# A change to a kernel

A Trainium2 kernel in raw Bass. Each change is traced through the code before it is run; then its result is given, and at the end why.

## The inputs

From the reference program:

~~~python
D_MODEL = 1024
BATCH = 1
SEQ = 512
DEPTH = 2
HEAD_DIM = 64
MLA_HEADS = 6
MLA_NOPE = 64
MLA_ROPE = 32
MLA_V = 64
MLA_QK = MLA_NOPE + MLA_ROPE
Q_LORA = 256
KV_LORA = 128
SWA_HEADS = 6
SWA_KV_HEADS = 2
SWA_GROUP = SWA_HEADS // SWA_KV_HEADS
WINDOW = 128
SB_HEADS = 4
BLOCK = 128
NUM_BUCKETS = 32
MAX_DISTANCE = 128
D_FF = 2816
ROPE_THETA = 10000.0
EPS = 1e-6
MLA_WIDTH = MLA_HEADS * MLA_V
SWA_WIDTH = SWA_HEADS * HEAD_DIM
SB_WIDTH = SB_HEADS * HEAD_DIM
D_MIX = MLA_WIDTH + SWA_WIDTH + SB_WIDTH
IN_SIZES = (Q_LORA, KV_LORA, MLA_ROPE,
            SWA_HEADS * HEAD_DIM, SWA_KV_HEADS * HEAD_DIM, SWA_KV_HEADS * HEAD_DIM,
            3 * SB_HEADS * HEAD_DIM)
D_IN = Q_LORA + KV_LORA + MLA_ROPE + (SWA_HEADS + 2 * SWA_KV_HEADS) * HEAD_DIM + 3 * SB_HEADS * HEAD_DIM
GRID_W = 64
CTX_LEN = 256
D_MIX_2 = D_MODEL
ATT_W = D_MIX_2 // 2
N_HEADS = ATT_W // HEAD_DIM
N_KV_HEADS = 2
GQA_GROUP = N_HEADS // N_KV_HEADS
KV_W = N_KV_HEADS * HEAD_DIM
CONV_K = 31
def setup_inputs(seed=0):
    out = dict(first_inputs(seed))
    for name, value in second_inputs(seed + 1).items():
        if name != "x":
            out[name + "_2"] = value
    return out
def setup_inputs(seed=0):
    import zlib
    import numpy as np
    out = dict(_drawn_inputs(seed))
    spreads = {}
    factors = {'q_a_norm': 5.783,
     'mla_q_norm': 6.277,
     'mla_k_norm': 6.503,
     'swa_q_norm': 5.161,
     'swa_k_norm': 5.638,
     'sinks': 8.0,
     'ctx_2': 4.221,
     'b_ada_2': 5.412,
     'norm_g_2': 8.0,
     'attn_sink_2': 8.0,
     'conv_b_2': 8.0,
     'conv_ln_g_2': 8.0,
     'conv_ln_b_2': 8.0,
     'b_four_2': 8.0,
     'final_g_2': 2.735}
    for name, (base, spread) in spreads.items():
        noise = np.random.default_rng([zlib.crc32(name.encode()), seed]).standard_normal(out[name].shape)
        drawn = base * np.exp(spread * noise) if base else spread * noise
        out[name] = __import__('jax').numpy.asarray(drawn.astype(out[name].dtype))
    for name, factor in factors.items():
        out[name] = (out[name] * factor).astype(out[name].dtype)
    return out
~~~

## The kernel

This version passes the check below. Parts that the changes do not touch are left out, as marked.

~~~python
import numpy as np
import concourse.bass as bass
import concourse.mybir as mybir
from concourse.alu_op_type import AluOpType as ALU
ACT = mybir.ActivationFunctionType
F32 = mybir.dt.float32
F32R = mybir.dt.float32r
I32 = mybir.dt.int32
AX = mybir.AxisListType.X
P = 128
D = 1024
KC = D // P
S = 512
NB = S // P
DEPTH = 2
EPS = 1e-6
D_FF = 2816
FC = D_FF // P
HD = 64
QL, KVL, ROPE = 256, 128, 32
QK = 96
MLA_H, SWA_H, SWA_KV, SB_H = 6, 6, 2, 4
# ... lines 23 to 25 left out
CTX = 256
NCB = CTX // P
B2_H, B2_G = 8, 4
CONV_K = 31
NEG = -1e30
MOD_W, MOD_ADA = 2 * 72, 2 * 24
FIRST_W, FIRST_ADA = 26, 4
FIRST_PE_W = 6
# ... lines 34 to 51 left out
V2 = dict(ng=0, cw=8, cb=70, lg=72, lb=74, fb=76)
# ... lines 53 to 55 left out
CST_N = 1761 + 128
# ... lines 57 to 68 left out
class Queue:
    def __init__(self, prog, eng, name):
        self.prog, self.eng, self.done, self.seen = prog, eng, Counter(prog.nc, name), {}
        self.holder = prog.nc.alloc_semaphore(name + "_hold") if name == "sp_done" else None
    def need(self, *marks):
        for m in marks:
            if m is None:
                continue
            if isinstance(m, (list, tuple)):
                self.need(*m)
                continue
            c = m.counter
            old = self.seen.get(c)
            if old and old[1] == m.coef and old[0] >= m.const:
                continue
            if m.coef == 0 and m.const <= 0:
                continue
            self.seen[c] = (m.const, m.coef)
            self.eng.wait_ge(c.sem, m.const if m.coef == 0 else self.prog.reg * m.coef + m.const)
            if m.coef and self.holder:
                self.eng.sem_inc(self.holder, 1)
    def run(self, ins):
        ins.then_inc(self.done.sem, 1)
        self.done.const += 1
        return self.prog.mark(self.done)
    def load(self, counter, dst, src):
        self.eng.dma_start(dst, src).then_inc(counter.sem, 16)
        counter.const += 16
        return self.prog.mark(counter)
class Prog:
    def __init__(self, nc):
        self.nc, self.reg, self.marks = nc, None, []
# ... lines 101 to 103 left out
        self.sp = Queue(self, nc.sync, "sp_done")
# ... lines 105 to 107 left out
    def dma_counter(self, name):
        c = Counter(self.nc, name)
        self.counters.append(c)
        return c
    def mark(self, counter):
        m = Mark(counter)
        self.marks.append(m)
        return m
    def barrier(self):
        self.nc.multi_engine_barrier(self.engines)
        for q in self.queues:
            for o in self.queues:
                q.seen[o.done] = (o.done.const, 0)
# ... lines 121 to 129 left out
        self.marks = []
    def repeat(self, n, body):
        start = {c: c.const for c in self.counters}
        first = len(self.marks)
# ... lines 134 to 159 left out
def build(nc, A, out):
    g = Prog(nc)
    pe, act, dve, sp = g.pe, g.act, g.dve, g.sp
    PE, SC, VE, GP = nc.tensor, nc.scalar, nc.vector, nc.gpsimd
    def exp_ln_tables():
        SC.preload_act_table_set("natural_log_exp_and_others")
    def silu_tables():
        SC.preload_act_table_set("silu_and_others")
# ... lines 168 to 170 left out
    def carve(base, size, items):
        made, off = [], 0
        for name, shape, dt in items:
            made.append(nc.alloc_sbuf_tensor_at(name, list(shape), dt, offset=base + off))
            off += (int(np.prod(shape[1:])) * 4 + 31) // 32 * 32
        assert off <= size, (items[0][0], off, size)
        return made
    cst = sb("cst", [P, CST_N])
    cos1, sin1 = sb("cos1", [P, S]), sb("sin1", [P, S])
    bmod = sb("bmod", [P, MOD_W + MOD_ADA])
    mods = sb("mods", [P, FIRST_W + DEPTH * LAYER_W])
    mods_ada = sb("mods_ada", [P, MOD_ADA, 2])
    cvec = sb("cvec", [P, KC * 3])
    vec1 = sb("vec1", [P, V1_N])
    vec2 = [sb(f"vec2_{l}", [P, V2_N]) for l in range(DEPTH)]
    fin_g = sb("fin_g", [P, KC])
    sink_row = sb("sink_row", [P, SWA_H])
    sink2_row = sb("sink2_row", [P, DEPTH * B2_H])
    sink2_neg = sb("sink2_neg", [P, DEPTH * B2_H])
    mod = [sb(f"mod{i}", [P, 24]) for i in range(4)]
    gain = [sb(f"gain{i}", [P, KC]) for i in range(4)]
    upmask = sb("upmask", [P, P], I32)
    small = sb("small", [P, 96])
    x = sb("x", [P, KC, S])
    sq = [sb(f"sq{i}", [P, S]) for i in range(2)]
    tmp = [sb(f"tmp{i}", [P, S]) for i in range(2)]
# ... lines 197 to 199 left out
    KB = 1024
    r_xs, r_stage, r_ring, r_misc = base, base + 32 * KB, base + 40 * KB, base + 72 * KB
    r_arena = base + 88 * KB
# ... lines 203 to 207 left out
    ah, al, mstage = carve(r_misc, 16 * KB, [("ah", [P, 2, S], F32R), ("al", [P, 2, S], F32R),
                                             ("mstage", [P, 2, D], F32)])
    (hid,) = carve(r_arena, arena_size, [("hid", [P, FC, S], F32)])
    (wuq, wukv, cq, kpe, _, va, qs, ks, vt, qc, kc, bias) = carve(r_arena, arena_size, [
        ("wuq", [P, 2, MLA_H * QK], F32), ("wukv", [P, MLA_H * 128], F32), ("cq", [P, 3, S], F32),
        ("kpe", [P, S], F32), ("pad", [P, P], F32), ("va", [P, NB, MLA_H * HD], F32), ("qs", [P, SWA_G, S], F32), ("ks", [P, S], F32),
        ("vt", [P, NB, 384], F32), ("qc", [P, 2, S], F32), ("kc", [P, 2, S], F32),
        ("bias", [P, NB, SWA_H, P], F32)])
# ... lines 216 to 220 left out
    FIRST_SLOTS = 8
    mfirst, afirst = carve(r_arena, T5_AT, [("mfirst", [P, FIRST_SLOTS, D], F32),
                                            ("afirst", [P, FIRST_W - FIRST_PE_W, P], F32)])
    qf, kf, pr = carve(r_xs, 32 * KB, [("qf", [P, MLA_H, S], F32), ("kf", [P, MLA_H, S], F32),
                                       ("pr", [P, 3, S], F32)])
    ptr_, kpr, ones_wide = carve(r_misc, 16 * KB, [("pt", [P, 2, S], F32), ("kpr", [P, S], F32),
                                                   ("ones_wide", [P, S], F32)])
    (hctx, ch, cl, q2, k2, v2, ga, u2, gc, fu, gf, k2c, v2c, u2c, gcc, fuc, gfc, acc
     ) = carve(r_arena, arena_size, [
        ("hctx", [P, KC, CTX], F32), ("ch", [P, KC, CTX], F32R), ("cl", [P, KC, CTX], F32R),
        ("q2", [P, 4, S], F32), ("k2", [P, S], F32), ("v2", [P, NB, P], F32), ("ga", [P, 4, S], F32),
        ("u2", [P, 2, S], F32), ("gc", [P, 2, S], F32), ("fu", [P, 2, S], F32), ("gf", [P, 2, S], F32),
        ("k2c", [P, CTX], F32), ("v2c", [P, NCB, P], F32),
        ("u2c", [P, 2, CTX], F32), ("gcc", [P, 2, CTX], F32),
        ("fuc", [P, 2, CTX], F32), ("gfc", [P, 2, CTX], F32), ("acc", [P, 2, S], F32)])
    cn, sn, ab = carve(r_xs, 32 * KB, [("cn", [P, NB, S], F32), ("sn", [P, NB, S], F32),
                                       ("ab", [P, NB, 2, 256], F32)])
    accc, cnc, snc, w4 = carve(r_arena + 8 * KB, 16 * KB, [
        ("accc", [P, 2, CTX], F32), ("cnc", [P, NCB, CTX], F32),
        ("snc", [P, NCB, CTX], F32), ("w4", [P, 2, 256], F32)])
    ot2, q2c, gac = carve(r_misc, 16 * KB, [("ot2", [P, NB, 512], F32), ("q2c", [P, 4, CTX], F32),
                                            ("gac", [P, 4, CTX], F32)])
    pr2, pt2, otc = carve(r_xs, 32 * KB, [("pr2", [P, 3, 640], F32), ("pt2", [P, 2, 640], F32),
                                          ("otc", [P, NCB, 512], F32)])
    ps = [nc.alloc_psum_tensor(f"ps{i}", [P, 512], F32) for i in range(8)]
    free = [None] * 8
    def C(name, n=P, p0=0, p1=P):
        return cst[p0:p1, CST[name]:CST[name] + n]
# ... lines 249 to 254 stand in the diff
        n = units["n"]
        units["n"] += 1
        s, r = n % 2, n % 4
        sp.need(units["stage_free"][s])
        landed = sp.load(stage_in[s], stage[:, s, :], src)
        act.need(landed, units["ring_free"][r])
        high = act.run(SC.activation(wh[:, r, :], stage[:, s, :], ACT.Copy))
        dve.need(landed, high, units["ring_free"][r])
        low = dve.run(VE.tensor_tensor(wl[:, r, :], stage[:, s, :], wh[:, r, :].bitcast(F32), ALU.subtract))
        units["stage_free"][s] = [high, low]
        return (r, low)
    ready = []
    def product(dst, r, xhs, xls, n=KC, chunks=None):
        for k in range(n):
            if chunks:
                pe.need(chunks[k])
            a, b = wh[:, r, k * P:(k + 1) * P], wl[:, r, k * P:(k + 1) * P]
            PE.matmul(dst, a, xhs[:, k, :], start=(k == 0), stop=False)
            PE.matmul(dst, a, xls[:, k, :], start=False, stop=False)
            last = PE.matmul(dst, b, xhs[:, k, :], start=False, stop=(k == n - 1))
        return last
    mod_state = dict(n=0, free=[None, None], acc=[None] * 8)
    def chunk_sums(tile, sums):
        last = {}
# ... lines 279 to 326 left out
        return m, act.run(SC.activation(out_ap, out_ap, ACT.Exp, scale=-0.5))
    eps_col = small[:, 95:96]
    norm_state = dict(sq=[None, None], tmp=[None, None], rs=[None, None], act_sq={})
# ... lines 330 to 338 left out
    def sum_squares(src, n, bank, x_ready=None):
        for k in range(KC):
            square(k, src, n, x_ready)
            add_square(k, n, bank)
    def norm_scale(n, bank, slot=0):
        act.need(norm_state["rs"][slot])
        free[bank], r = rms_rstd(ps[bank][:, 0:n], D, rstd[slot][:, 0:n], norm_state["sum"])
        return r
    def modulate(src, n, gn, shift, H, L, vec_ready, operands_free, r, slot=0):
        rs, t_of, chunks = rstd[slot][:, 0:n], lambda k: tmp[k % 2][:, 0:n], []
        scaled, high = {}, {}
        dve.need(r, vec_ready, operands_free)
        act.need(vec_ready, operands_free)
        for k in range(KC + 1):
            if k < KC:
                dve.need(norm_state["tmp"][k % 2])
                scaled[k] = dve.run(VE.scalar_tensor_tensor(t_of(k), src[:, k, :], gn[:, k:k + 1], rs, ALU.mult,
                                                            ALU.mult))
                act.need(scaled[k])
                high[k] = act.run(SC.activation(H[:, k, :], t_of(k), ACT.Identity, bias=shift[:, k:k + 1]))
            if k:
                j = k - 1
                dve.need(high[j], scaled[j])
                l = dve.run(VE.scalar_tensor_tensor(L[:, j, :], t_of(j), shift[:, j:j + 1],
                                                    H[:, j, :].bitcast(F32), ALU.add, ALU.subtract))
                norm_state["tmp"][j % 2] = [high[j], l]
                chunks.append(l)
        norm_state["rs"][slot] = l
# ... lines 367 to 385 stand in the diff
    first = []
    while on_pe or on_dve:
        first += [(*p, False) for p in on_dve[:2]] + [(*p, True) for p in on_pe[:1]]
        on_dve, on_pe = on_dve[2:], on_pe[1:]
# ... lines 390 to 398 stand in the diff
    dve.need(all_in)
    posf, ang, fold, turns = tmp[1], sq[0], sq[1], rstd[0]
    TWO_PI_PARTS = (6.28125, 0.0019350051879882812, 3.0199159819567e-07)
    m = dve.run(VE.tensor_copy(posf[:, :], pos_i))
    dve.need(m)
    ang_m = dve.run(VE.tensor_scalar(ang[:, :], posf[:, :], C("freq", 1), None, ALU.mult))
    for quarter, table in ((0.0, sin1), (np.pi / 2, cos1)):
# ... lines 406 to 427 left out
    first = ps[6][:, 0:3 * (FIRST_PE_W + FIRST_ADA)].rearrange("p (t v) -> p t v", v=3)
    dve.run(VE.tensor_copy(mods[:, 0:FIRST_PE_W], first[:, 0:FIRST_PE_W, 0]))
    dve.run(VE.tensor_copy(mods_ada[:, 0:FIRST_ADA, :], first[:, FIRST_PE_W:, 1:3]))
    free[7] = dve.run(VE.tensor_copy(mods[:, FIRST_PE_W:FIRST_W], ps[7][:, 0:FIRST_W - FIRST_PE_W]))
    gp_in = nc.alloc_semaphore("gp_in")
    gp_done = nc.alloc_semaphore("gp_done")
    bias_stored = nc.alloc_semaphore("bias_stored")
    scratch = nc.dram_tensor("bias_scratch", [SWA_H, P, NB * P], F32, kind="Internal").ap()
# ... lines 436 to 440 left out
    GP.dma_start(relT[:, :], A["rel"][0:1, :].broadcast_to([P, N_BUCKETS * SWA_H])).then_inc(gp_in, 16)
    GP.dma_start(posrow[:, :], A["positions"][0:1, :].broadcast_to([P, S])).then_inc(gp_in, 16)
# ... lines 443 to 455 left out
    gp_run(GP.tensor_tensor(relD[:, SWA_H:], relT[:, SWA_H:], relT[:, :-SWA_H], ALU.subtract))
    n_row = t5n[:, :, :].rearrange("p b k -> p (b k)")
    for b, thr in enumerate(t5_thresholds(), start=1):
        gp_run(GP.tensor_scalar(t5clamp[:, :], n_row, float(thr), float(thr - 1), ALU.min, ALU.max))
        for h in range(SWA_H):
            d = b * SWA_H + h
# ... lines 462 to 465 left out
    for h in range(SWA_H):
        gp_run(GP.tensor_scalar(t5sum[:, h, :], t5sum[:, h, :], 1.0, relT[:, h:h + 1], ALU.mult, ALU.add))
        gp_run(GP.affine_select(out=t5sum[:, h, 0:P], in_=t5sum[:, h, 0:P], compare_op=ALU.is_ge, fill=NEG, base=0,
                                pattern=[[-1, P]], channel_multiplier=1))
# ... lines 470 to 475 stand in the diff
    g.barrier()
    sp.need(x_in)
    g.end_layer()
    norm_state.update(sq=[None, None], rs=[None, None], tmp=[None, None])
    free[6] = free[7] = None
    def u1(name, row):
        return A[name][bass.ds(row, 1)].rearrange("a p n -> (a p) n")
    def mod_part(dstL, n, src, bias0, need, half=False):
        dve.need(need)
        m = dve.run(VE.tensor_tensor(dstL, src, bmod[:, bass.ds(bias0, n)], ALU.add))
# ... lines 486 to 488 left out
        return m
    def make_mod(dstL, dstG, src, bias0, n, gains, need):
        m = mod_part(dstL[:, 0:n], n, src, bias0, need)
        dve.need(m)
# ... lines 493 to 505 stand in the diff
                    if last and c == 1:
                        ahead.append(prep(A["down"][bass.ds(down_row + part, 1)].rearrange("a p n -> (a p) n")))
                    else:
                        ahead.append(prep(A["gu"][bass.ds(unit_row + i * 4 + 2 * c + 2 + part, 1)]
                                          .rearrange("a p n -> (a p) n")))
                marks = []
                for part in range(2):
                    r, split = ready.pop(0)
                    bank = 2 * c + part
                    pe.need(split, free[bank])
                    first_unit = isinstance(i, int) and i == 0 and c == 0 and part == 0
                    m = pe.run(product(ps[bank][:, :], r, xh, xl, chunks=chunks if first_unit else None))
                    units["ring_free"][r] = m
                    marks.append(m)
# ... lines 520 to 531 left out
                m = dve.run(VE.tensor_tensor(hid[:, bass.ds(i * 2 + c, 1), :].rearrange("p a n -> p (a n)"),
                                             tmp[c][:, :], ps[2 * c + 1][:, :], ALU.mult))
                free[2 * c + 1] = tbuf[c] = m
            mm = mod_columns(round_w + 2 * round_a, sums)
            dve.need(mm)
            free[6] = dve.run(VE.tensor_copy(w_cols(w0 + i * round_w, round_w), ps[6][:, 0:round_w]))
            if round_a:
                free[6] = dve.run(VE.tensor_copy(
                    mods_ada[:, bass.ds(ada0 + i * round_a, round_a), :],
                    ps[6][:, round_w:round_w + 2 * round_a].rearrange("p (t v) -> p t v", v=2)))
            st["hidden"] = m
        g.repeat(FC // 2 - 1, up)
        up(FC // 2 - 1, last=True)
        norm_state["tmp"] = list(tbuf)
        norm_state["sq"] = [mod_state["acc"][0]] * 2
# ... lines 547 to 568 stand in the diff
                ins = PE.matmul(ps[m][:, :], b, ah[:, j, :], start=False, stop=last, skip_group_check=True)
                if last:
                    dn = done = pe.run(ins)
                    dve.need(dn, gate_ready)
                    free[m] = dve.run(VE.scalar_tensor_tensor(x[:, m, :], ps[m][:, :], gate[:, m:m + 1], x[:, m, :],
                                                              ALU.mult, ALU.add))
                    if m >= 2:
                        add_square(m - 2, S, 0)
                    square(m, x, S, free[m])
            m = done if last else pe.run(ins)
            split_free[j] = m
# ... lines 580 to 586 stand in the diff
            for u in range(4):
                down(i * 4 + 2 + u, u % 2, nxt=down_src(i * 4 + 4 + u))
        rounds = (FC - 2) // 4 - 1
# ... lines 590 to 595 stand in the diff
    def turn(dst_ap, bank, src_of, n, need):
        pe.need(free[bank], *need)
        for c in range(n):
            ins = PE.transpose(ps[bank][:, c * P:(c + 1) * P], src_of(c), C("ident"))
# ... lines 600 to 615 stand in the diff
        ssb = (6, 7)
        def in_a(t, _):
            if t + 2 < n_in:
                ready.append(prep(u1("win1", l * n_in + t + 2)))
            else:
                ready.append(prep(following.pop(0)))
            r, split = ready.pop(0)
            bank = t % 4
            pe.need(split, free[bank])
# ... lines 625 to 630 stand in the diff
            act.need(m)
            if t < 3:
                free[bank] = act.run(SC.activation(cq[:, t, :], psb[:, :], ACT.Copy))
            elif t == 3:
                free[bank] = act.run(SC.activation(kpe[HD:QK, :], psb[HD:QK, :], ACT.Copy))
            elif t < 8:
                act.need(sqf[s])
                T[t, "sq"] = act.run(SC.activation(sq[s][:, :], psb[:, :], ACT.Square))
            elif t in (8, 13, 14):
                act.need(tf[s])
                T[t, "v"] = act.run(SC.activation(tmp[s][:, :], psb[:, :], ACT.Copy))
                free[bank] = T[t, "v"]
            elif t < 11:
                free[bank] = act.run(SC.activation(qc[:, t - 9, :], psb[:, :], ACT.Copy, scale=HD ** -0.5))
            else:
                free[bank] = act.run(SC.activation(kc[:, t - 11, :], psb[:, :], ACT.Copy))
        def in_c(t, _):
            bank, s = t % 4, t % 2
            if 4 <= t < 8:
# ... lines 650 to 654 left out
                m1, rs = rms_rstd(ps[b][:, :], HD, rstd[s][:, :], m)
# ... lines 656 to 661 left out
            elif t in (8, 13, 14):
                b = 4 + s
                m = turn(None, b, lambda c: tmp[s][:, c * P:(c + 1) * P], NB, [T[t, "v"]])
                tf[s] = m
                col = {8: 0, 13: 128, 14: 256}[t]
                dve.need(m)
                free[b] = dve.run(VE.tensor_copy(vt[:, :, col:col + P],
                                                 ps[b][:, :].rearrange("p (b n) -> p b n", b=NB)))
        qgain, mqgain = small[:, 0:1], small[:, 1:2]
        dve.need(h_ready)
        dve.run(VE.tensor_scalar(qgain, vec1[:, V1["sq"]:V1["sq"] + 1], HD ** -0.5, None, ALU.mult))
        qg_m = dve.run(VE.tensor_scalar(mqgain, vec1[:, V1["mq"]:V1["mq"] + 1], QK ** -0.5, None, ALU.mult))
# ... lines 674 to 682 stand in the diff
            for c in range(n):
                act.need(sqf[c])
                a = act.run(SC.activation(sq[c][:, :], cq[:, c0 + c, :], ACT.Square))
                pe.need(a)
                m = sqf[c] = pe.run(PE.matmul(ps[b][:, :], C("ones"), sq[c][:, :], start=(c == 0), stop=(c == n - 1)))
            m1, rs = rms_rstd(ps[b][:, :], width, rstd[j][:, :], m)
            free[b] = m1
            dve.need(rs)
            for c in range(n):
                gc_ = vec1[:, V1[gcol] + c:V1[gcol] + c + 1]
                lat.append(dve.run(VE.scalar_tensor_tensor(cq[:, c0 + c, :], cq[:, c0 + c, :], gc_, rstd[j][:, :],
# ... lines 694 to 711 left out
        free[5], kr_ready = rotate(kr, ps[5], r_)
        items = [(kind, h) for h in range(MLA_H) for kind in ("q", "k")]
        W = {}
# ... lines 715 to 772 left out
        g.barrier()
        ss = small[:, 72:72 + 3 * NB]
        block_m, norm_m = {}, dict(junk=None, scaled=None)
        pbuf, ptbuf = [None] * 3, [None] * 2
# ... lines 777 to 784 left out
        W = {}
        def at_a(it, n):
            kind, h, b = it
            bank = n % 4
            L = (b + 1) * P
# ... lines 790 to 796 left out
        def at_b(it, n):
            kind, h, b = it
            bank, L, c = n % 4, (b + 1) * P, n % 16
# ... lines 800 to 814 left out
        def at_e(it, n):
            kind, h, b = it
            bank, L, s, c, j = n % 4, (b + 1) * P, n % 3, n % 16, h % 2
# ... lines 818 to 842 left out
        def at_c(it, n):
            kind, h, b = it
            L, s, t = (b + 1) * P, n % 3, n % 2
# ... lines 846 to 897 left out
        W = {}
# ... lines 899 to 994 left out
        g.barrier()
# ... lines 996 to 1010 left out
        norm_state.update(sq=[swt, swt], rs=[None, None], tmp=[norm_m["junk"]] * 2)
        for t in range(KC):
            nxt = u1("wout1", l * KC + t + 2) if t + 2 < KC else following.pop(0)
            ready.append(prep(nxt))
            r, split = ready.pop(0)
            bank = 2 + t % 4
            pe.need(split, free[bank])
            m = pe.run(product(ps[bank][:, :], r, xh, xl, chunks=None if t else y_chunks))
            units["ring_free"][r] = m
            dve.need(m)
            upd = free[bank] = dve.run(VE.scalar_tensor_tensor(x[:, t, :], ps[bank][:, :], gate[:, t:t + 1], x[:, t, :],
                                                               ALU.mult, ALU.add))
            square(t, x, S, upd)
            if t:
                add_square(t - 1, S, 7)
# ... lines 1026 to 1039 stand in the diff
        h = modulate(x, S, gain[0], mod[0], xh, xl, vr[0], None, None)
        ffn(unit0, l * 2 * FC, UP_W1, w_at, 0, mod[0][:, 16:24], b0 + 16, h,
            [u1("win1", l * n_in), u1("win1", l * n_in + 1)], later_mods)
        h = modulate(x, S, gain[1], mod[1], xh, xl, vr[1], norm_state["sum"], norm_scale(S, 0))
# ... lines 1044 to 1056 stand in the diff
            free[i] = None
        norm_state.update(sq=[None, None], rs=[None, None], tmp=[None, None])
        g.barrier()
        g.end_layer()
    block2(nc, g, A, out, locals())
def block2(nc, g, A, out, env):
    pe, act, dve, sp = g.pe, g.act, g.dve, g.sp
    PE, SC, VE = nc.tensor, nc.scalar, nc.vector
# ... lines 1065 to 1071 stand in the diff
    (cn, sn, cnc, snc, w4, acc, accc, ot2, otc, ab, pr2, pt2) = (
        env[k] for k in "cn sn cnc snc w4 acc accc ot2 otc ab pr2 pt2".split())
    (sq, tmp, rstd, small, mod, gain, fin_g, misc_in, out_done, square, add_square) = (
        env[k] for k in "sq tmp rstd small mod gain fin_g misc_in out_done square add_square".split())
    mods_ada = env["mods_ada"]
# ... lines 1077 to 1095 stand in the diff
                                  MOD_W + 24 * l, 24, env["vec2"][l][:, 0:8], None)
    dve.run(VE.tensor_scalar(env["sink2_neg"][:, :], env["sink2_row"][:, :], -1.0, None, ALU.mult))
    def layer2(l):
        with_ctx = l < DEPTH - 1
        vec2, modL, modC = env["vec2"][l], mod[l], mod[2 + l]
        sink2_row, sink2_neg = (env[k][:, l * B2_H:(l + 1) * B2_H] for k in ("sink2_row", "sink2_neg"))
        X = dict(n=S, nb=NB, H=xh, L=xl, q=q2, k=k2, v=v2, ga=ga, u=u2, gc=gc, fu=fu, gf=gf, acc=acc, ot=ot2,
                 cn=cn, sn=sn, res=x, gate=modL)
        Z = dict(n=CTX, nb=NCB, H=ch, L=cl, q=q2c, k=k2c, v=v2c, ga=gac, u=u2c, gc=gcc, fu=fuc, gf=gfc, acc=accc,
                 ot=otc, cn=cnc, sn=snc, res=hctx, gate=modC)
# ... lines 1106 to 1115 stand in the diff
            return (0, 1) if with_ctx or t in (4, 5) else (0,)
        SZ = (X, Z)
        def run_product(t, z, chunks=None):
            bank, r = 2 * z + t % 2, T["unit", t]
            pe.need(free[bank])
            T[t, z] = pe.run(product(ps[bank][:, 0:SZ[z]["n"]], r, SZ[z]["H"], SZ[z]["L"], chunks=chunks))
            if z == streams(t)[-1]:
                units["ring_free"][r] = T[t, z]
        def in_a(t, _):
            nxt = A["win2"][l * n_in + t + 2] if t + 2 < n_in else A["wout2"][l * KC + t + 2 - n_in]
            ready.append(prep(nxt))
            T["unit", t], split = ready.pop(0)
# ... lines 1128 to 1135 stand in the diff
                st = SZ[z]
                n = st["n"]
                bank = 2 * z + t % 2
                src = ps[bank][:, 0:n]
                act.need(T[t, z])
                if t < 4 or t == 4:
                    dst = st["q"][:, t, :] if t < 4 else st["k"][:, :]
                    T[t, z, "e"] = free[bank] = act.run(
                        SC.activation(dst, src, ACT.Copy, scale=HD ** -0.5 if t < 4 else 1.0))
                elif t == 5:
                    b_ = tmp[z][:, 0:n]
                    act.need(bufs["tmp"][z])
                    T[t, z, "e"] = free[bank] = act.run(SC.activation(b_, src, ACT.Copy))
# ... lines 1149 to 1154 left out
                    bufs["sq"][z] = st["u", t - 8] = dve.run(VE.scalar_tensor_tensor(st["u"][:, t - 8, :], sq[z][:, 0:n], 1.0,
                                                                    st["u"][:, t - 8, :], ALU.add, ALU.mult))
# ... lines 1157 to 1174 left out
                bufs["ctmp"][t % 2] = dve.run(VE.tensor_tensor(dst, dst, rstd[t % 2][:, :], ALU.add))
# ... lines 1176 to 1184 left out
        act_streams = (X, Z) if with_ctx else (X,)
        def conv_and_norm():
            for zi, st in enumerate(act_streams):
                n, u, ac = st["n"], st["u"], st["acc"]
                last = [None, None]
# ... lines 1190 to 1224 left out
                    st["ln", c] = dve.run(VE.scalar_tensor_tensor(ac[:, c, :], ac[:, c, :],
                                                                  vec2[:, V2["lg"] + c:V2["lg"] + c + 1],
                                                                  rstd[zi][:, 0:n], ALU.mult, ALU.mult))
# ... lines 1228 to 1239 left out
        g.barrier()
# ... lines 1241 to 1249 left out
        for zi, st in enumerate(act_streams):
            n, nb = st["n"], st["nb"]
# ... lines 1252 to 1285 left out
        g.barrier()
# ... lines 1287 to 1289 left out
        W, pbuf, ptbuf, smf = {}, [None] * 3, [None] * 2, [None] * 8
# ... lines 1291 to 1306 left out
        def at_b(it, n):
# ... lines 1308 to 1310 left out
            L, K = ps[bank][:, 0:nl], ps[bank + 1][:, 0:CTX]
# ... lines 1312 to 1357 left out
        def at_d(it, n):
# ... lines 1359 to 1361 left out
            vals = [v2[:, kb, r0:r0 + HD] for kb in lo] + [v2c[:, cb, r0:r0 + HD] for cb in range(NCB)]
# ... lines 1363 to 1367 left out
            ptbuf[t] = m
            dve.need(m, W[it, "r"])
            smf[c] = free[bank] = dve.run(VE.tensor_scalar(SZ[z]["ot"][:, b, h * HD:(h + 1) * HD], ps[bank][:, 0:HD],
                                                           scol(c, 7), None, ALU.mult))
            if n >= 4:
                beside(3)
# ... lines 1374 to 1417 stand in the diff
                ready.append(prep(A["wout2"][l * KC + t + 2]))
            elif l + 1 < DEPTH:
                ready.append(prep(A["win2"][(l + 1) * n_in + t + 2 - KC]))
            r, split = ready.pop(0)
# ... lines 1422 to 1429 stand in the diff
                                                             st["gate"][:, 16 + t:17 + t], st["res"][:, t, :],
                                                             ALU.mult, ALU.add))
                if st is X:
                    square(t, x, S, free[bank])
                    if t:
                        add_square(t - 1, S, 7)
        add_square(KC - 1, S, 7)
    for l in range(DEPTH):
        layer2(l)
    r = norm_scale(S, 7)
    dve.need(r)
    for k in range(KC):
        m = dve.run(VE.scalar_tensor_tensor(x[:, k, :], x[:, k, :], fin_g[:, k:k + 1], rstd[0][:, :],
# ... lines 1443 to 1446 left out
def constants():
# ... lines 1448 to 1494 left out
    cnc, snc = dft(CTX)
    return dict(cst=c, upmask=up, cos2=np.cos(a2).astype(f), sin2=np.sin(a2).astype(f), cn=cn, sn=sn, cnc=cnc, snc=snc)
def kernel(**inputs):
    import concourse.bacc as bacc
    from concourse.bass_utils import run_bass_kernel_spmd
    I = {k: np.asarray(v) for k, v in inputs.items()}
    def cols(v):
        return np.ascontiguousarray(v.reshape(-1, P).T)
    def unit(w, columns):
        return w[:, columns].reshape(KC, P, P).transpose(1, 0, 2).reshape(P, D)
    def unit_list(w):
        return w.reshape(KC, P, -1, P).transpose(2, 1, 0, 3).reshape(-1, P, D)
    def gate_up(w):
        t = unit_list(w)
        return np.stack([t[:FC], t[FC:]], 1).reshape(2 * FC, P, D)
    def pad_rows(v):
        return np.concatenate([v, np.zeros(P - v.shape[0], v.dtype)])[:, None]
    layers = range(DEPTH)
    a = constants()
    a["xT"] = np.ascontiguousarray(I["x"][0].T.reshape(KC, P, S).transpose(1, 0, 2))
    a["ctxT"] = np.ascontiguousarray(I["ctx_2"][0].T.reshape(KC, P, CTX).transpose(1, 0, 2))
    a["positions"] = np.ascontiguousarray(I["positions"])
    a["rel"] = np.ascontiguousarray(I["rel_bias"].reshape(1, -1))
# ... lines 1518 to 1528 stand in the diff
    a["w4"] = np.ascontiguousarray(I["w_four_2"].reshape(DEPTH, 2, P, 256).transpose(0, 2, 1, 3))
# ... lines 1530 to 1541 stand in the diff
    for name, v in a.items():
        v = np.ascontiguousarray(v)
        arrays["in_" + name] = v
        aps[name] = nc.dram_tensor("in_" + name, v.shape, mybir.dt.from_np(v.dtype), kind="ExternalInput").ap()
    out = nc.dram_tensor("out_0", (P, KC, S), F32, kind="ExternalOutput").ap()
# ... lines 1547 to 1549 left out
    return y.transpose(1, 0, 2).reshape(D, S).T.reshape(1, S, D)
~~~

## The check

Each version is built for the chip and then run in the instruction-level simulator with its race detector on. The run must end, and the outputs must be finite and agree with the reference within bounds. A version can fail by a data race, a semaphore race, a deadlock, NaN or inf, wrong values, a read of memory that it has not written, or a refusal by the build. The simulator fills memory that was never written with NaN and refuses most reads of bytes that still belong to an earlier tile.

## Change 1, to the kernel above

~~~diff
--- before.py
+++ after.py
@@ -249,6 +249,7 @@
     stage_in = [g.dma_counter(f"stage_in{i}") for i in range(2)]
     mod_in = [g.dma_counter(f"mod_in{i}") for i in range(FIRST_SLOTS)]
     misc_in = g.dma_counter("misc_in")
+    tables_in = g.dma_counter("tables_in")
     out_done = g.dma_counter("out_done")
     units = dict(n=0, stage_free=[None, None], ring_free=[None] * 4)
     def prep(src):
@@ -367,19 +368,13 @@
         return chunks
     def first_load(dst, src):
         return sp.load(misc_in, dst, src)
-    first_load(cvec[:, :], A["cvec"])
-    first_load(bmod[:, :], A["bmod"])
-    first_load(cst[:, :], A["cst"])
-    first_load(upmask[:, :], A["upmask"])
-    first_load(fin_g[:, :], A["final_g"])
+    cvec_in = sp.load(tables_in, cvec[:, :], A["cvec"])
     pos_i = tmp[0][:, :].bitcast(I32)
-    first_load(pos_i, A["positions"][0:1, :].broadcast_to([P, S]))
     m_eps = dve.run(VE.memset(eps_col, EPS))
-    all_in = g.mark(misc_in)
     silu_tables()
-    act.need(all_in, m_eps)
+    act.need(cvec_in, m_eps)
     c_ready = act.run(SC.activation(cvec[:, :], cvec[:, :], ACT.Silu))
-    pe.need(c_ready, all_in)
+    pe.need(c_ready)
     first_free = [None] * FIRST_SLOTS
     on_pe = [(t, t) for t in range(FIRST_PE_W)] + [(MOD_W + t, FIRST_PE_W + t) for t in range(FIRST_ADA)]
     on_dve = [(FIRST_PE_W + t, t) for t in range(FIRST_W - FIRST_PE_W)]
@@ -390,9 +385,18 @@
     marks = {}
     for t, (tile, col, pe_tile) in enumerate(first):
         marks[pe_tile] = first_mod_tile(A["wmod"][tile], t, col, pe_tile)
-        if t == FIRST_SLOTS:
-            x_in = sp.load(misc_in, x[:, :, :], A["xT"])
-    pe.need(marks[False])
+        if t == FIRST_SLOTS - 1:
+            first_load(bmod[:, :], A["bmod"])
+            first_load(cst[:, :], A["cst"])
+            first_load(upmask[:, :], A["upmask"])
+            first_load(fin_g[:, :], A["final_g"])
+            all_in = first_load(pos_i, A["positions"][0:1, :].broadcast_to([P, S]))
+        if t == 2 * FIRST_SLOTS:
+            sp.need(all_in)
+            first_load(vec1[:, :], A["vec1"][0])
+            first_load(sink_row[:, :], A["sinks"][0:1, :].broadcast_to([P, SWA_H]))
+            x_in = first_load(x[:, :, :], A["xT"])
+    pe.need(marks[False], all_in)
     for j in range(FIRST_W - FIRST_PE_W):
         ins = PE.matmul(ps[7][:, j:j + 1], afirst[:, j, :], C("ones", 1), start=True, stop=True)
     first_done = pe.run(ins)
@@ -470,6 +474,8 @@
         GP.dma_start(scratch[h], t5sum[:, h, :]).then_inc(bias_stored, 16)
     GP.wait_ge(bias_stored, 16 * SWA_H)
     exp_ln_tables()
+    prep(A["gu"][0])
+    prep(A["gu"][1])
     act.need(free[7], x_in)
     sum_squares(x, S, 7)
     norm_scale(S, 7)
@@ -493,13 +499,22 @@
         return dve.run(VE.scalar_tensor_tensor(dstG[:, :], dstL[:, 8:16], 1.0, gains, ALU.add, ALU.mult))
     def w_cols(tile, n):
         return mods[:, bass.ds(tile, n)]
-    def ffn(unit_row, down_row, round_w, w0, ada0, gate, gate_tile, chunks, following, after_up):
+    def ffn(unit_row, down_row, round_w, w0, ada0, gate, gate_tile, chunks, following, after_up, crossing=False):
         round_a = 4 - round_w
         silu_tables()
         st = dict(hidden=None)
         tbuf = list(norm_state["tmp"])
         mod_state["acc"] = [norm_state["sq"][j // 4] for j in range(8)]
+        split_free, split_done = [None, None], {}
+        def split_hidden(k, j):
+            src = hid[:, bass.ds(k, 1), :].rearrange("p a n -> p (a n)")
+            act.need(st["hidden"], split_free[j])
+            h = act.run(SC.activation(ah[:, j, :], src, ACT.Copy))
+            dve.need(h, st["hidden"], split_free[j])
+            split_done[j] = dve.run(VE.tensor_tensor(al[:, j, :], src, ah[:, j, :].bitcast(F32), ALU.subtract))
         def up(i, last=False):
+            if last:
+                split_hidden(0, 0)
             for c in range(2):
                 ahead = []
                 for part in range(2):
@@ -547,22 +562,15 @@
         exp_ln_tables()
         gate_ready = mod_part(gate, 8, w_cols(gate_tile, 8), gate_tile, free[6], half=True)
         after_up()
-        split_free, split_done = [None, None], {}
-        def split_hidden(k, j):
-            src = hid[:, bass.ds(k, 1), :].rearrange("p a n -> p (a n)")
-            act.need(st["hidden"], split_free[j])
-            h = act.run(SC.activation(ah[:, j, :], src, ACT.Copy))
-            dve.need(h, st["hidden"], split_free[j])
-            split_done[j] = dve.run(VE.tensor_tensor(al[:, j, :], src, ah[:, j, :].bitcast(F32), ALU.subtract))
         def down(k, j, first=False, last=False, nxt=None):
             ready.append(prep(nxt))
             if not last:
                 split_hidden(k + 1, 1 - j)
             r, split = ready.pop(0)
             pe.need(split, split_done[j])
-            if first:
-                pe.need(*free)
             for m in range(KC):
+                if first:
+                    pe.need(free[m])
                 a, b = wh[:, r, m * P:(m + 1) * P], wl[:, r, m * P:(m + 1) * P]
                 PE.matmul(ps[m][:, :], a, ah[:, j, :], start=first, stop=False, skip_group_check=True)
                 PE.matmul(ps[m][:, :], a, al[:, j, :], start=False, stop=False, skip_group_check=True)
@@ -580,7 +588,6 @@
             units["ring_free"][r] = m
         def down_src(k):
             return A["down"][bass.ds(down_row + k, 1)].rearrange("a p n -> (a p) n")
-        split_hidden(0, 0)
         down(0, 0, first=True, nxt=down_src(2))
         down(1, 1, nxt=down_src(3))
         def down_four(i):
@@ -590,6 +597,8 @@
         g.repeat(rounds, down_four)
         for k in range(2 + 4 * rounds, FC):
             nxt = down_src(k + 2) if k + 2 < FC else following.pop(0)
+            if crossing and k == FC - 2:
+                units["n"] = -(-units["n"] // 4) * 4
             down(k, k % 2, last=(k == FC - 1), nxt=nxt)
         for m in (KC - 2, KC - 1):
             add_square(m, S, 0)
@@ -600,16 +609,16 @@
         return pe.run(ins)
     def mixer1(l, gate, chunks, following):
         h_ready = chunks[-1]
-        mi = []
-        sp.need(h_ready)
-        sp.eng.wait_ge(bias_stored, 16 * SWA_H)
         act.eng.wait_ge(bias_stored, 16 * SWA_H)
         dve.eng.wait_ge(bias_stored, 16 * SWA_H)
-        mi.append(sp.load(misc_in, wuq[:, :, :], u1("wuq", l).rearrange("p (k n) -> p k n", k=2)))
-        mi.append(sp.load(misc_in, wukv[:, :], u1("wukv", l)))
-        for h in range(SWA_H):
-            bias_in = sp.load(misc_in, bias[:, :, h, :], scratch[h].rearrange("p (b k) -> p b k", b=NB))
-        lat_in = bias_in
+        def load_arena():
+            sp.need(h_ready)
+            sp.eng.wait_ge(bias_stored, 16 * SWA_H)
+            sp.load(misc_in, wuq[:, :, :], u1("wuq", l).rearrange("p (k n) -> p k n", k=2))
+            sp.load(misc_in, wukv[:, :], u1("wukv", l))
+            for h in range(SWA_H):
+                m = sp.load(misc_in, bias[:, :, h, :], scratch[h].rearrange("p (b k) -> p b k", b=NB))
+            T["loads"] = m
         T = {}
         n_in = len(IN1_COLS)
         sqf, rsf, tf = list(norm_state["sq"]), list(norm_state["rs"]), list(norm_state["tmp"])
@@ -625,6 +634,8 @@
             m = pe.run(product(ps[bank][:, :], r, xh, xl, chunks=None if t else chunks))
             units["ring_free"][r] = m
             T[t] = m
+            if t == 4:
+                load_arena()
         def in_b(t, _):
             bank, m, s = t % 4, T[t], t % 2
             psb = ps[bank]
@@ -674,9 +685,8 @@
         skewed(list(range(n_in)), [in_a, in_b, in_c])
         g.barrier()
         dve.run(VE.memset(ones_wide[:, :], 1.0))
-        act.need(mi, lat_in)
-        pe.need(mi, lat_in)
-        dve.need(lat_in)
+        for q in (act, pe, dve):
+            q.need(T["loads"])
         lat = []
         for j, (c0, n, width, gcol) in enumerate(((0, 2, QL, "qa"), (2, 1, KVL, "kva"))):
             b = 6 + j
@@ -1026,14 +1036,11 @@
         add_square(KC - 1, S, 7)
     def layer1(l):
         unit0, n_in = l * (2 * 2 * FC), len(IN1_COLS)
-        v = [sp.load(misc_in, vec1[:, :], u1("vec1", l)),
-             sp.load(misc_in, sink_row[:, :], A["sinks"][bass.ds(l, 1), :].broadcast_to([P, SWA_H]))]
-        in_vec = v[-1]
-        ready.append(prep(u1("gu", unit0)))
-        ready.append(prep(u1("gu", unit0 + 1)))
+        ready.extend([(0, None), (1, None)])
+        units.update(n=2, stage_free=[None, None], ring_free=[None] * 4)
         w_at = FIRST_W + l * LAYER_W
         b0 = l * 72
-        vr = [make_mod(mod[0], gain[0], w_cols(b0, 16), b0, 16, vec1[:, 0:8], in_vec), None, None]
+        vr = [make_mod(mod[0], gain[0], w_cols(b0, 16), b0, 16, vec1[:, 0:8], None), None, None]
         def later_mods():
             vr[1] = make_mod(mod[1], gain[1], w_cols(b0 + 24, 24), b0 + 24, 24, vec1[:, 8:16], free[6])
             vr[2] = make_mod(mod[2], gain[2], w_cols(b0 + 48, 16), b0 + 48, 16, vec1[:, 16:24], free[6])
@@ -1044,13 +1051,16 @@
         mixer1(l, mod[1][:, 16:24], h,
                [u1("wout1", l * KC), u1("wout1", l * KC + 1), u1("gu", unit0 + 2 * FC), u1("gu", unit0 + 2 * FC + 1)])
         h = modulate(x, S, gain[2], mod[2], xh, xl, vr[2], norm_state["sum"], norm_scale(S, 7))
+        sp.need(h[-1])
+        sp.load(misc_in, vec1[:, :], u1("vec1", l + 1))
+        next_vectors = sp.load(misc_in, sink_row[:, :], A["sinks"][bass.ds(l + 1, 1), :].broadcast_to([P, SWA_H]))
         ffn(unit0 + 2 * FC, l * 2 * FC + FC, UP_W2, w_at + UP_W1 * (FC // 2),
             FIRST_ADA + l * (UP_ADA2 * (FC // 2)), mod[2][:, 16:24], b0 + 64, h,
-            [u1("win2", 0), u1("win2", 1)], lambda: None)
+            [u1("gu", unit0 + 4 * FC), u1("gu", unit0 + 4 * FC + 1)], lambda: None, crossing=True)
         norm_scale(S, 0)
+        sp.need(next_vectors)
     with nc.Fori(0, DEPTH, engines=g.engines) as l:
         layer1(l)
-        units.update(n=0, stage_free=[None, None], ring_free=[None] * 4)
         mod_state.update(n=0, free=[None, None], acc=[None] * 8)
         ready.clear()
         for i in range(8):
@@ -1065,7 +1075,7 @@
     (prep, product, ready, units, free, ps, C, u1, turn, make_mod, sum_squares, modulate, rms_rstd) = (
         env[k] for k in ("prep", "product", "ready", "units", "free", "ps", "C", "u1", "turn", "make_mod",
                          "sum_squares", "modulate", "rms_rstd"))
-    norm_scale = env["norm_scale"]
+    norm_scale, tables_in = env["norm_scale"], env["tables_in"]
     (x, xh, xl, hctx, q2, k2, v2, ga, u2, gc, fu, gf, q2c, k2c, v2c, gac, u2c, gcc, fuc, gfc) = (
         env[k] for k in "x xh xl hctx q2 k2 v2 ga u2 gc fu gf q2c k2c v2c gac u2c gcc fuc gfc".split())
     ch, cl = env["ch"], env["cl"]
@@ -1077,19 +1087,17 @@
     cos1, sin1, eps_col, norm_state = env["cos1"], env["sin1"], env["eps_col"], env["norm_state"]
     exp_ln_tables, silu_tables = env["exp_ln_tables"], env["silu_tables"]
     n_in = len(IN2_COLS)
-    sp.load(misc_in, cos1[:, :], A["cos2"])
-    sp.load(misc_in, sin1[:, :], A["sin2"])
-    sp.load(misc_in, hctx[:, :, :], A["ctxT"])
+    ready.extend([(0, None), (1, None)])
+    units.update(n=2, stage_free=[None, None], ring_free=[None] * 4)
     for l in range(DEPTH):
         sp.load(misc_in, env["vec2"][l][:, :], A["vec2"][l])
-    first = sp.load(misc_in, env["sink2_row"][:, :],
-                    A["sinks2"].rearrange("l h -> (l h)")[None, :].broadcast_to([P, DEPTH * B2_H]))
-    ready.append(prep(A["win2"][0]))
-    ready.append(prep(A["win2"][1]))
-    dve.need(first)
-    act.need(first)
-    pe.need(first)
-    sp.need(first)
+    vectors_in = sp.load(misc_in, env["sink2_row"][:, :],
+                         A["sinks2"].rearrange("l h -> (l h)")[None, :].broadcast_to([P, DEPTH * B2_H]))
+    sp.load(tables_in, cos1[:, :], A["cos2"])
+    sp.load(tables_in, sin1[:, :], A["sin2"])
+    tables = sp.load(tables_in, hctx[:, :, :], A["ctxT"])
+    dve.need(vectors_in)
+    act.need(vectors_in)
     for l in range(DEPTH):
         for v in range(2):
             mods_ready = make_mod(mod[2 * v + l], gain[2 * v + l], env["mods_ada"][:, 24 * l:24 * (l + 1), v],
@@ -1106,10 +1114,15 @@
         hx_chunks = modulate(x, S, gain[l], modL, xh, xl, mods_ready, norm_state["sum"] if l else None,
                              norm_scale(S, 7) if l else None)
         hx = hx_chunks[-1]
-        sum_squares(hctx, CTX, 6)
-        hc = modulate(hctx, CTX, gain[2 + l], modC, ch, cl, mods_ready, norm_state["sum"],
-                      norm_scale(CTX, 6, slot=1), slot=1)[-1]
-        silu_tables()
+        hc = {}
+        def ctx_norm():
+            act.need(tables)
+            dve.need(tables)
+            sum_squares(hctx, CTX, 6)
+            hc[0] = modulate(hctx, CTX, gain[2 + l], modC, ch, cl, mods_ready, norm_state["sum"],
+                             norm_scale(CTX, 6, slot=1), slot=1)[-1]
+            silu_tables()
+            bufs.update(sq=list(norm_state["sq"]), tmp=list(norm_state["tmp"]), ctmp=list(norm_state["rs"]))
         T = {}
         bufs = dict(sq=list(norm_state["sq"]), tmp=list(norm_state["tmp"]), ctmp=list(norm_state["rs"]))
         def streams(t):
@@ -1128,8 +1141,10 @@
             pe.need(split)
             run_product(t, 0, None if t else hx_chunks)
         def in_z(t, _):
+            if t == 0:
+                ctx_norm()
             if 1 in streams(t):
-                pe.need(hc)
+                pe.need(hc[0])
                 run_product(t, 1)
         def in_b(t, z):
             if z in streams(t):
@@ -1374,44 +1389,44 @@
         skewed(items, [at_a, at_b, at_c, at_d])
         for _ in aside:
             pass
-        silu_tables()
-        for st in act_streams:
-            for c in range(2):
-                act.need(st["ln", c])
-                a = act.run(SC.activation(st["acc"][:, c, :], st["acc"][:, c, :], ACT.Silu,
-                                          bias=vec2[:, V2["lb"] + c:V2["lb"] + c + 1]))
-                dve.need(a)
-                dve.run(VE.tensor_tensor(st["gc"][:, c, :], st["gc"][:, c, :], st["acc"][:, c, :], ALU.mult))
-        exp_ln_tables()
-        g.barrier()
+        out_m, attention_done = [smf], ptbuf
         order = [Z, X] if with_ctx else [X]
-        if with_ctx:
-            pass
+        tf = [None, None]
         for st in order:
             n, nb = st["n"], st["nb"]
             H, L = st["H"], st["L"]
-            if st is X and with_ctx:
-                g.barrier()
-            tf = [None, None]
-            for f in range(KC):
+            marks = {}
+            if st is X:
+                act.need(attention_done)
+                dve.need(attention_done)
+            for f in (0, 1, 2, 3, 6, 7, 4, 5):
                 if f < 4:
                     bank, s = f % 2, f % 2
-                    m = turn(None, bank, lambda b: st["ot"][:, b, f * P:(f + 1) * P], nb, [])
+                    attention_done = m = turn(None, bank, lambda b: st["ot"][:, b, f * P:(f + 1) * P], nb, out_m)
                     dve.need(m, tf[s])
                     m = free[bank] = dve.run(VE.tensor_tensor(tmp[s][:, 0:n], ps[bank][:, 0:n], st["ga"][:, f, :],
                                                               ALU.mult))
                     src = tmp[s][:, 0:n]
+                elif f > 5:
+                    m, src = None, st["gf"][:, f % 2, :]
                 else:
-                    m = None
-                    src = (st["gc"] if f < 6 else st["gf"])[:, f % 2, :]
+                    c = f % 2
+                    src = st["gc"][:, c, :]
+                    if c == 0:
+                        silu_tables()
+                    act.need(st["ln", c])
+                    a = act.run(SC.activation(st["acc"][:, c, :], st["acc"][:, c, :], ACT.Silu,
+                                              bias=vec2[:, V2["lb"] + c:V2["lb"] + c + 1]))
+                    dve.need(a)
+                    m = dve.run(VE.tensor_tensor(src, src, st["acc"][:, c, :], ALU.mult))
                 act.need(m)
                 h = act.run(SC.activation(H[:, f, :], src, ACT.Copy))
                 dve.need(h, m)
-                lo_ = dve.run(VE.tensor_tensor(L[:, f, :], src, H[:, f, :].bitcast(F32), ALU.subtract))
+                marks[f] = dve.run(VE.tensor_tensor(L[:, f, :], src, H[:, f, :].bitcast(F32), ALU.subtract))
                 if f < 4:
-                    tf[s] = lo_
-            st["y"] = lo_
-        y_ready = [st["y"] for st in order]
+                    tf[s] = marks[f]
+            st["y"] = [marks[f] for f in range(KC)]
+        exp_ln_tables()
         norm_state.update(sq=[None, None], rs=[None, None], tmp=[list(tf), list(tf)])
         for t in range(KC):
             if t + 2 < KC:
@@ -1422,8 +1437,8 @@
             for z, st in enumerate((X, Z) if with_ctx else (X,)):
                 bank = 2 + 2 * z + t % 2
                 n = st["n"]
-                pe.need(split, y_ready, free[bank])
-                m = pe.run(product(ps[bank][:, 0:n], r, st["H"], st["L"]))
+                pe.need(split, free[bank])
+                m = pe.run(product(ps[bank][:, 0:n], r, st["H"], st["L"], chunks=None if t else st["y"]))
                 units["ring_free"][r] = m
                 dve.need(m)
                 free[bank] = dve.run(VE.scalar_tensor_tensor(st["res"][:, t, :], ps[bank][:, 0:n],
@@ -1518,11 +1533,11 @@
     a["cvec"] = np.ascontiguousarray(np.stack([cols(I["c"]), cols(I["c_2"]), cols(I["c_ctx_2"])], 2).reshape(P, -1))
     a["bmod"] = np.concatenate([cols(I["b_mod"]), cols(I["b_ada_2"])], 1)
     a["wmod"] = np.concatenate([unit_list(I["w_mod"][l]) for l in layers] + [unit_list(I["w_ada_2"][l]) for l in layers])
-    a["gu"] = np.concatenate([gate_up(I[n][l]) for l in layers for n in ("w_ffn1_gu", "w_ffn2_gu")])
     a["down"] = np.concatenate([I[n][l].reshape(FC, P, D) for l in layers for n in ("w_ffn1_down", "w_ffn2_down")])
     a["win1"] = np.stack([unit(I["w_in"][l], c) for l in layers for c in IN1_COLS])
     a["wout1"] = np.concatenate([unit_list(I["w_out"][l]) for l in layers])
     a["win2"] = np.stack([unit(I["w_in_2"][l], c) for l in layers for c in IN2_COLS])
+    a["gu"] = np.concatenate([gate_up(I[n][l]) for l in layers for n in ("w_ffn1_gu", "w_ffn2_gu")] + [a["win2"][:2]])
     a["wout2"] = np.concatenate([unit_list(I["w_out_2"][l]) for l in layers])
     a["wuq"] = np.stack([I["w_uq"][l].reshape(2, P, -1).transpose(1, 0, 2).reshape(P, -1) for l in layers])
     a["wukv"] = np.ascontiguousarray(I["w_ukv"])
@@ -1530,12 +1545,12 @@
     a["vec1"] = np.stack([np.concatenate([
         cols(I["norm_g"][l]), cols(I["q_a_norm"][l]), cols(I["kv_a_norm"][l]), pad_rows(I["mla_q_norm"][l]),
         pad_rows(I["mla_k_norm"][l]), np.tile(I["swa_q_norm"][l], 2)[:, None], np.tile(I["swa_k_norm"][l], 2)[:, None],
-        cols(I["out_norm"][l])], 1) for l in layers])
+        cols(I["out_norm"][l])], 1) for l in (*layers, DEPTH - 1)])
     a["vec2"] = np.stack([np.concatenate([
         cols(I["norm_g_2"][l]), I["conv_w_2"][l][:, :P].T, I["conv_w_2"][l][:, P:].T, cols(I["conv_b_2"][l]),
         cols(I["conv_ln_g_2"][l]), cols(I["conv_ln_b_2"][l]), cols(I["b_four_2"][l])], 1) for l in layers])
     a["final_g"] = cols(I["final_g_2"])
-    a["sinks"] = np.ascontiguousarray(I["sinks"])
+    a["sinks"] = np.concatenate([I["sinks"], I["sinks"][-1:]])
     a["sinks2"] = np.ascontiguousarray(I["attn_sink_2"])
     nc = bacc.Bacc("TRN2", target_bir_lowering=False, num_devices=1)
     arrays, aps = {}, {}
~~~

### Trace

1. Hunks in order.
- New DMA counter `tables_in`.
- Start: only `cvec` loads first, on `tables_in`; `pe.need` drops `all_in`.
- First loop: five constant loads at `t == 7`; `vec1`, `sink_row`, `x` at `t == 16`, on `misc_in`; the ones-matmul needs `all_in`.
- Two `prep` calls of `gu[0]`, `gu[1]` before the barrier (stage 0/1, ring 0/1).
- `ffn`: `split_hidden(0, 0)` moves into `up(last=True)`; `pe.need(free[m])` per bank; `crossing` rounds `units["n"]` up.
- `mixer1`: arena loads move to `t == 4`; waits on `T["loads"]`.
- `layer1`: ring slots 0, 1 assumed filled; next `vec1`/`sink_row` loaded before the second `ffn`; the reset of `units` leaves the loop end.
- `block2`: `cos1`, `sin1`, `hctx` on `tables_in`; `ctx_norm` moves into `in_z(0)`.
- Output stage: two barriers removed, order `(0,1,2,3,6,7,4,5)`, per-chunk marks.
- Host: `gu`, `vec1`, `sinks` extended.

2. Start. `cvec_in` is alone on `tables_in`, wait at 16. `first` has 20 + 10 = 30 tiles, so `t == 7` and `t == 16` occur. `misc_in`: five loads give `all_in` = 80; `sp.need(all_in)` precedes the next three, so nothing later fills that 80. `x_in` = 128 covers `vec1` and `sink_row`; `sp.need(x_in)` and the barrier precede layer 0. Does `first_mod_tile` read `cst` before `t == 7`? Its body is left out.

3. Early `prep`. `units["n"]` is 0, 1: stage 0/1, ring 0/1. ACT and DVE work finishes under `g.barrier()`, which matches `(0, None), (1, None)`. Whether the stage or ring region holds a start-up alias is in lines 197 to 207, left out; `mfirst`, `afirst` lie in `r_arena`.

4. Unit count. Before: n = 2 after the two preps in `layer1`; now n = 2 by `update`. Counted over the units that run (the traced `units["n"]` is lower by a multiple of 4), ffn1 adds 44 + 22 = 66: 68. `win1` with 15 units (t up to 14): 83. `wout1` 8: 91. ffn2 up: 135. `down(0..19)`: 155. At k = 20 = FC − 2, `units["n"]` rounds up to a multiple of 4 (156 in this count): slot 0, stage 0; k = 21 gives 157: slot 1, stage 1.

5. Does the skipped number overwrite a live slot? Unit down20 was n = 153 (slot 1), down21 n = 154 (slot 2), down19 n = 152 (slot 0). In `down(20)`, prep into slot 0 waits `ring_free[0]`, the mark of down19, already issued. In `down(21)`, prep into slot 1 waits down20's mark, issued before. Stage 0 is used twice running (154, 156); `sp.need(units["stage_free"][s])` holds the second load. The marks of `stage_in[1]` follow the counter. No cycle and no overwrite.

6. Indices. `unit0 + 4*FC` for l = 1 is 88 + 88 = 176, 177; `gu` has 176 + 2 rows, the last two `win2[:2]`. `vec1[2]` and `sinks[2]` exist through the padding.

7. Next vectors. `sp.need(h[-1])` is DVE's last op of the third `modulate`, after `mixer1` with its barriers and after `make_mod` made `gain[2]` from `vec1[:, 16:24]`. The second `ffn` has `lambda: None` and reads no `vec1` on printed lines. `sp.need(next_vectors)` then the barrier orders the next layer's reads. The wait value is the full `misc_in` count.

8. `split_hidden(0, 0)` before the last `up`. `st["hidden"]` is the mark from the repeated loop's `hid` write, on DVE after `hid[0]`; `ah`, `al` occupy `r_misc` 0–8 KiB, `mstage` 8–16 KiB, so no overlap with `mod_tile` staging. Earlier users of those bytes (`pt`, `kpr`, `ones_wide`, previous `ah`) finished before `modulate`. How a mark from inside `repeat` is valued after it is in lines 134 to 159, left out. `split_hidden(1, 1)` in `down(0)` uses the final `hidden`.

9. `pe.need(free[m])` per bank: each `start=True` matmul into `ps[m]` waits for that bank's reader; bank 6 waits `free[6]`. PE writes bank m while DVE reads another bank only.

10. `load_arena`. `T` is bound before `in_a` runs. Writers to `wuq`, `wukv`, `bias` still wait `h_ready` and `bias_stored`; ACT's `cq` writes are disjoint bytes. `T["loads"]` is the last of eight loads and no further `misc_in` load is issued until step 7.

11. `block2`. `vectors_in` covers three loads on `misc_in`; `tables` = 48 on `tables_in`, whose first 16 `end_layer` has cleared. `hctx` is read by `ctx_norm` after `act.need(tables)`, `dve.need(tables)`; `cos1` readers on DVE follow that wait. PE lost its wait; no printed PE line reads these tensors.

12. `ctx_norm` against `in_b`. It writes `sq`, `tmp`, `rstd[1]` with `norm_state` marks at `in_z(0)`; `in_b` uses `tmp` first at t = 5, after `bufs.update`. Bank 6 is not among banks 0–3 of the products. ACT `in_b(0,0)` waits only for PE's product 0, issued ahead of the `add_square` matmuls, so no cycle.

13. Removed barrier after attention. `ch` is arena 8–16 KiB, `cl` 16–24 KiB. `accc` is 8–10 KiB, `cnc` 10–12, `snc` 12–14, `w4` 14–16. So `accc` shares bytes with `ch[:, 0]` (8–9 KiB) and `ch[:, 1]` (9–10 KiB), each chunk 256 × 4 = 1 KiB.

14. Layer 0, `order = [Z, X]`, st = Z. At f = 0: `SC.activation(H[:, 0, :], src, ACT.Copy)` writes `ch[:, 0]`, which is `accc[:, 0, :]`. f = 1 writes `accc[:, 1, :]`. The Silu used to run, with the multiply into `gcc`, before the barrier and before any H write. It now runs at f = 4, after f = 0, 1, 2, 3, 6, 7: `SC.activation(st["acc"][:, c, :], st["acc"][:, c, :], ACT.Silu, ...)` reads `accc[:, 0]`, which holds H chunk 0 instead of the normed convolution, and writes Silu of it back over `ch[:, 0]`. Both `gcc` and the context's H chunks 0, 1 are corrupted; `cl` keeps the old low part.

15. Race or values? The f = 0 H write follows `act.need(m)`, a DVE mark after the `"ln"` writes in the DVE stream (`for _ in aside` drains before). The Silu's read of `ch[:, 0]` and its overwrite against DVE's read `H[:, 0].bitcast(F32)` (`marks[0]`): f = 2 has `dve.need(m, tf[0])` with `tf[0] = marks[0]`, then `act.need(m)`; f = 3 likewise for `marks[1]`. `marks[0]` itself waited `h`. So every access is chained by semaphores. PE's product then waits each `st["y"]` chunk; `marks[4]` follows Silu 0 through `dve.need(a)`, yet PE reads `ch[:, 0]` after `marks[0]` only, with `chunks[0]`. However Z's product follows X's product at t = 0, which waited X's later DVE marks, so it is ordered. These are fixed allocations, already written, and the values are finite.

16. Rest of the stage. `turn` into banks 0, 1 waits `free[bank]` and all `smf`. For X, `attention_done` is Z's last transpose, protecting `otc`, `pr2`, `pt2` under `xh`/`xl`. In layer 1 it is `ptbuf`, PE's last readers. `acc` for X ends the arena and overlaps no H.

17. Weighing. The certain fault is step 14: layer 0's context update is computed from wrong H chunks and a wrong gate, `hctx` goes wrong, and layer 1's context keys and values (t = 4, 5) carry it into `x`, with large gains. A race from the removed barriers is possible but not shown on printed lines. The forecast is finite, wrong values.

Verdict before the run: it gives wrong values (chance of passing: 7 in 100).

### Result

The version read memory that it had not written, or went out of bounds.

~~~text
RuntimeError: Attempt to read data for sbuf tensor accc_109 (id: 97) accessed memory that's potentially conflicting with
  - ch_89 (line 174, 
~~~

## Trying a fix

Steps 13 and 14 found this fault: `accc_109` (id 97) is the tile that the context's late Silu reads, and `ch_89`, allocated on line 174 in `carve`, is the tile whose chunk 0 was written over it at f = 0. The message is cut after that line number. The repair finishes Silu and multiply for both context chunks before the first `ch` write; `acc` and `xh` do not overlap.

~~~diff
--- before.py
+++ after.py
@@ -1392,4 +1392,12 @@
         out_m, attention_done = [smf], ptbuf
         order = [Z, X] if with_ctx else [X]
+        def gate_conv(st, c):
+            if c == 0:
+                silu_tables()
+            act.need(st["ln", c])
+            a = act.run(SC.activation(st["acc"][:, c, :], st["acc"][:, c, :], ACT.Silu,
+                                      bias=vec2[:, V2["lb"] + c:V2["lb"] + c + 1]))
+            dve.need(a)
+            return dve.run(VE.tensor_tensor(st["gc"][:, c, :], st["gc"][:, c, :], st["acc"][:, c, :], ALU.mult))
         tf = [None, None]
         for st in order:
@@ -1400,4 +1408,7 @@
                 act.need(attention_done)
                 dve.need(attention_done)
+            else:
+                gated = [gate_conv(st, c) for c in range(2)]
+                act.need(gated)
             for f in (0, 1, 2, 3, 6, 7, 4, 5):
                 if f < 4:
@@ -1413,11 +1424,5 @@
                     c = f % 2
                     src = st["gc"][:, c, :]
-                    if c == 0:
-                        silu_tables()
-                    act.need(st["ln", c])
-                    a = act.run(SC.activation(st["acc"][:, c, :], st["acc"][:, c, :], ACT.Silu,
-                                              bias=vec2[:, V2["lb"] + c:V2["lb"] + c + 1]))
-                    dve.need(a)
-                    m = dve.run(VE.tensor_tensor(src, src, st["acc"][:, c, :], ALU.mult))
+                    m = gate_conv(st, c) if st is X else gated[c]
                 act.need(m)
                 h = act.run(SC.activation(H[:, f, :], src, ACT.Copy))
~~~

For the context, both Silus and both multiplies now precede every write to `ch`, and `act.need(gated)` orders the first such write behind the last read of `accc`. The main stream keeps its late Silu, and no count or space changes. The remaining risk is a race that the stopped run never reached, where the barriers were removed. A pass is more likely than not. Chance of passing: 77 in 100.

The patched version passed the check.

The run confirms that gating both context chunks before the `ch` writes removes the refused read, and no race showed; the patched version was not run on a chip. The patch cures the fault. It gives up the late gating for the context stream only, in layer 0. `act.need(gated)` was not tested alone. That `acc` and `xh` do not overlap rests on the place of `xh`, which is on left-out lines.

## Why change 1 failed

The deciding rule is the check's: most reads of bytes last written under another tensor's name are refused, even where semaphores order the two. The passing kernel had the same overlap, but there the Silu and the multiply into `gc` ran before `g.barrier()` and before any H write. By the code, a chip would compute wrong context values (not run).

The trace in hindsight. Steps 13 and 14 found the overlap and the order correctly. Step 15 chose the wrong class: "These are fixed allocations, already written, and the values are finite." It assumed that ordered, written bytes can be read under any name, and asked only "Race or values?". The check's text says the simulator "refuses most reads of bytes that still belong to an earlier tile". Step 14 had itself shown that the last writer and the reader go by different names. The run therefore stops at that read, before any output is compared, and step 17's "finite, wrong values" is never reached.

With step 4's n taken over the units that run, the counts in steps 2, 4, 5, 6 and 13 recount correctly. The race that step 17 called possible names no pair; the patched version keeps the barriers removed and the detector raised nothing, which settles nothing about the chip.

To carry over. When a change moves a read past writes to a tensor carved over the same SBUF bytes, work out the byte ranges and the name under which they were last written. If it differs from the reader's name, the simulator refuses most such reads, even when semaphores order them.
